# A change to a kernel

A Trainium2 kernel in Tile. Each change is traced through the code before it is run; then its result is given, and at the end why.

## The inputs

From the reference program:

~~~python
D_MODEL = 1024
BATCH = 1
SEQ = 256
DEPTH = 1
DEC_BATCH = 1
DEC_SEQ = 1024
PAST_LEN = 512
GRID_W = 64
HEAD_DIM = 64
MIX_WIDTH = D_MODEL
GROUP_WIDTH = MIX_WIDTH // 4
H_SWA = GROUP_WIDTH // HEAD_DIM
KV_SWA = H_SWA // 2
WINDOW = 128
BLOCK = 128
H_GQA = GROUP_WIDTH // HEAD_DIM
KV_GQA = H_GQA // 2
HY_CH = GROUP_WIDTH
HY_ORDER = 2
HY_BANDS = 16
HY_EMB = 2 * HY_BANDS + 1
HY_FH = 64
HY_TARGET = 1e-2
HY_FAST = 0.3
HY_SLOW = 1.5
H_GLA = 4
DV_GLA = GROUP_WIDTH // H_GLA
DK_GLA = DV_GLA // 2
GLA_RANK = 16
GLA_CHUNK = 64
GLA_NORM = 16.0
D_FF = 2816
N_MOD = 9
ROPE_THETA = 10000.0
EPS = 1e-6
IN_SIZES = (H_SWA * HEAD_DIM, KV_SWA * HEAD_DIM, KV_SWA * HEAD_DIM,
            3 * HY_CH,
            H_GQA * HEAD_DIM, KV_GQA * HEAD_DIM, KV_GQA * HEAD_DIM,
            H_GLA * DK_GLA, H_GLA * DK_GLA, H_GLA * DV_GLA, 2 * GLA_RANK, H_GLA * DV_GLA)
IN_WIDTH = sum(IN_SIZES)
kernel_name = 'hymba_style_diffusion_prefix_step'
~~~

The reference program's inputs, by name, type and shape:

~~~text
x_prompt: float32 [1, 256, 1024]
x_sample: float32 [1, 1024, 1024]
cache_swa_k: float32 [1, 1, 512, 2, 64]
cache_swa_v: float32 [1, 1, 512, 2, 64]
cache_gqa_k: float32 [1, 1, 512, 2, 64]
cache_gqa_v: float32 [1, 1, 512, 2, 64]
state_gla: float32 [1, 1, 2, 4, 32, 64]
c: float32 [1, 1024]
c_ctx: float32 [1024]
w_mod: float32 [1, 1024, 9216]
b_mod: float32 [1, 9216]
norm_g: float32 [1, 3, 1024]
ffn_w_in: float32 [1, 2, 1024, 5632]
ffn_w_out: float32 [1, 2, 2816, 1024]
w_in: float32 [1, 1024, 2592]
w_out: float32 [1, 1024, 1024]
mix_g: float32 [1, 1024]
swa_sink: float32 [1, 4]
qk_norm_g: float32 [1, 2, 64]
hy_conv_w: float32 [1, 3, 768]
hy_conv_b: float32 [1, 768]
hy_w1: float32 [1, 33, 64]
hy_b1: float32 [1, 64]
hy_w2: float32 [1, 64, 64]
hy_b2: float32 [1, 64]
hy_w3: float32 [1, 64, 1024]
hy_freq: float32 [1, 2, 64]
hy_bias: float32 [1, 2, 256]
gla_gate_w: float32 [1, 2, 16, 128]
gla_gate_b: float32 [1, 2, 128]
final_g: float32 [1024]
~~~

## The kernel

This version passes the check below. Parts that the changes do not touch are left out, as marked.

~~~python
from contextlib import ExitStack
import concourse.bass as bass
import concourse.tile as tile
from concourse import mybir
import copy
F32 = mybir.dt.float32
F32R = mybir.dt.float32r
ACTF = mybir.ActivationFunctionType
ALU = mybir.AluOpType
AX = mybir.AxisListType
PSUM = bass.MemoryType.PSUM
DRAM = bass.MemoryType.DRAM
T_LAT, T_CTX, T_ALL = 1024, 256, 1280
CHUNKS = [(0, 512), (512, 512), (1024, 256)]
EPS = 1e-6
class Env:
    def __init__(self, tc):
        self.tc = tc
        self.nc = tc.nc
        self.seq = 0
    def set_banks(self, stack, alias=(), keep=False, side=None, **banks):
        self.banks = dict(self.banks) if keep else {}
        for n, b in banks.items():
            self.banks[n] = stack.enter_context(self.tc.tile_pool(name="ps" + n, bufs=b, space=PSUM, side=side))
        for n, other in alias:
            self.banks[n] = self.banks[other]
    def with_banks(self, stack, **kw):
        other = copy.copy(self)
        other.set_banks(stack, **kw)
        return other
    def psum(self, name="a"):
        return self.banks[name].tile([128, 512], F32, tag="ps", name="ps")
    def load(self, out, in_):
        if out.dtype == F32R:
            out = out.bitcast(F32)
        if in_.dtype == F32R:
            in_ = in_.bitcast(F32)
        return self.nc.sync.dma_start(out=out, in_=in_)
def split_hi_lo(E, src, hi, lo, hi_engine="act", lo_engine="pool"):
    nc = E.nc
    if hi_engine == "act":
        nc.scalar.activation(out=hi, in_=src, func=ACTF.Copy)
    elif hi_engine == "dve":
        nc.vector.tensor_copy(hi, src)
    else:
        nc.gpsimd.tensor_copy(hi, src)
    eng = nc.gpsimd if lo_engine == "pool" else nc.vector
    low = eng.tensor_tensor(out=lo, in0=src, in1=hi.bitcast(F32), op=ALU.subtract)
    if lo_engine == "dve":
        E.last_low = low.ins
def rsqrt_into(E, pool, out, ssum, scale, n, width=512, tags=("rs_v", "rs_r", "rs_t"), tiles=None,
# ... lines 52 to 54 left out
    if tiles is None:
        tiles = [pool.tile([128, width], F32, tag=tag, name="rs") for tag in tags]
# ... lines 57 to 65 left out
R_HALF = 0.7071067811865476
MAGIC = 12582912.0
INV_2PI = 0.15915494309189535
C1, C2, C3 = 6.28125, 0.00193500518798828125, 3.01991598e-07
PI_F = 3.1415925
def dft_consts(np):
    out = {}
    for nm, J in (("lat", 8), ("ctx", 2)):
# ... lines 74 to 81 left out
        L = 128 * J
# ... lines 83 to 91 left out
def swp(a):
    return a[:, ::-1]
def fft(E, pool, J, W, stage1, dst, halves=None):
# ... lines 95 to 99 left out
    if halves is None:
        a = pool.tile([128, 2, 4, W], F32, tag="fa", name="fa")
        b = pool.tile([128, 2, 4, W], F32, tag="fb", name="fb")
# ... lines 103 to 108 left out
    def pair(f_re, f_im):
        step = f_im - f_re + J
        flat = dst.rearrange("p r j w -> p (r j) w")
        return flat[:, f_re:f_re + step + 1:step]
    g = nc.gpsimd
    c = pool.tile([128, 2, 2, W], F32, tag="fc", name="fc")
    d = pool.tile([128, 2, 2, W], F32, tag="fd", name="fd")
# ... lines 116 to 122 left out
    A, B, P, M = (pool.tile([128, 2, W], F32, tag=f"f{n}", name=f"f{n}") for n in "ABPM")
# ... lines 124 to 127 left out
    e = pool.tile([128, 2, W], F32, tag="fe", name="fe")
    f = pool.tile([128, 2, W], F32, tag="ff", name="ff")
# ... lines 130 to 134 left out
def fft_from_dft(E, pool, J, W, banks, dst):
    nc = E.nc
    if J == 2:
        keep = pool.tile([128, 2, W], F32, tag="fk", name="fk")
        nc.scalar.activation(out=keep, in_=banks[1], func=ACTF.Copy)
        def stage1(lo, n, op, out):
            nc.vector.tensor_tensor(out=out.rearrange("p r j w -> p (r j) w"), in0=banks[0], in1=keep, op=op)
    else:
        keep = {}
        for q in (2, 3):
            k = pool.tile([128, 2, 2, W], F32, tag=("fc", "fd")[q - 2], name="fk")
            nc.scalar.activation(out=k, in_=banks[q], func=ACTF.Copy)
            keep[q] = k
        def stage1(lo, n, op, out):
            q = lo // 2
            nc.vector.tensor_tensor(out=out.rearrange("p r j w -> p j r w"), in0=banks[q], in1=keep[q + 2], op=op)
    fft(E, pool, J, W, stage1, dst)
def fft_from_sbuf(E, pool, J, W, src, dst):
    nc = E.nc
    def stage1(lo, n, op, out):
        h = J // 2
        nc.vector.tensor_tensor(out=out, in0=src[:, :, lo:lo + n], in1=src[:, :, lo + h:lo + h + n], op=op)
    fft(E, pool, J, W, stage1, dst)
def alloc_banks(E, J, W):
    if J == 2:
        return [E.psum("h").rearrange("p (r w) -> p r w", r=2) for _ in range(2)]
    return [E.psum("h").rearrange("p (j r w) -> p j r w", j=2, r=2) for _ in range(4)]
def bank_at(banks, J, j, r):
    return banks[j][:, r] if J == 2 else banks[j // 2][:, j % 2, r]
def forward_dft(E, pool, J, W, load_mats, u, dst):
    nc = E.nc
    banks = alloc_banks(E, J, W)
    for j in range(J):
        m = load_mats(0, j)
        for r in range(2):
            nc.tensor.matmul(bank_at(banks, J, j, r), lhsT=m[:, r], rhs=u[:, j], start=True, stop=True)
    fft_from_dft(E, pool, J, W, banks, dst)
def hyena_mlp(E, pool, zsrc, L, w1, w2, cols, h2):
    nc = E.nc
    for c0 in range(0, L, 512):
        n = min(512, L - c0)
        h = pool.tile([64, 512], F32, tag="mz", name="mz")[:33, :n]
        E.load(h, zsrc[:, c0:c0 + n])
        for layer, w in ((0, w1), (1, w2)):
            ps = E.psum("s")[:64, :n]
            nc.tensor.matmul(ps, lhsT=w, rhs=h, start=True, stop=True)
            arg = pool.tile([64, 512], F32, tag="ma", name="ma")[:, :n]
            k = pool.tile([64, 512], F32, tag="mk", name="mk")[:, :n]
# ... lines 183 to 189 left out
            out = h2[:, c0:c0 + n] if layer else pool.tile([64, 512], F32, tag="mz", name="mh")[:, :n]
# ... lines 191 to 193 left out
def hyena_taps(E, pool, J, h2, w3, dec, hdst):
    nc = E.nc
    wv = w3.rearrange("k (d o c) -> k d o c", d=2, o=2)
    for j in range(J):
        dj = pool.tile([128, 256], F32, tag="dj", name="dj")
        E.load(dj, dec[:, j])
        for o in range(2):
            ps = E.psum("s").rearrange("p (d c) -> p d c", d=2)
            nc.tensor.matmul(ps, lhsT=h2[:, j::J], rhs=wv[:, :, o], start=True, stop=True)
            t = pool.tile([128, 2, 256], F32, tag="ht", name="ht")
# ... lines 204 to 208 left out
def hyena_spectra(E, pool, mats, J, W, SW, hsrc, dft, kdst):
    nc = E.nc
    h = J // 2
    for o in range(2):
        for g in range(256 // W):
            gs = slice(g * W, g * W + W)
            sums = [pool.tile([128, 2, h, W], F32, tag=t, name=t) for t in ("sa", "sd")]
            for lo in range(0, h, 2):
                n = min(2, h - lo)
                banks = [E.psum("h").rearrange("p (j r w) -> p j r w", r=2, w=W) for _ in range(2)]
                for q in range(2):
                    for jl in range(n):
                        j = h * q + lo + jl
                        jj = (J - j) % J
                        m0 = mats.tile([128, 2, 128], F32, tag="m0", name="m0")
                        m1 = mats.tile([128, 2, 128], F32, tag="m1", name="m1")
                        hj = mats.tile([128, 2, W], F32, tag="hj", name="hj")
# ... lines 226 to 238 left out
            for s0 in range(0, W, SW):
# ... lines 240 to 244 left out
                ks = pool.tile([128, 2, J, SW], F32, tag="ks", name="ks")
# ... lines 246 to 248 left out
def hyena_conv3(E, raw, cw, cb, out, n):
    nc = E.nc
    nc.vector.tensor_scalar(out=out, in0=raw[:, 1:n + 1], scalar1=cw[:, 1:2], scalar2=cb,
                            op0=ALU.mult, op1=ALU.add)
    nc.vector.scalar_tensor_tensor(out=out, in0=raw[:, 0:n], scalar=cw[:, 0:1], in1=out, op0=ALU.mult, op1=ALU.add)
    nc.vector.scalar_tensor_tensor(out=out, in0=raw[:, 2:n + 2], scalar=cw[:, 2:3], in1=out, op0=ALU.mult, op1=ALU.add)
def hyena(E, P, seq, zrows, cw, cb, bias, dft, kspec, mixg, y_out):
    nc = E.nc
    J = 8 if seq == "lat" else 2
    T = 128 * J
    W = 128 if seq == "lat" else 256
    G = 256 // W
    pool = P["hy"]
    def load_mats(s, j):
        m = P["hym"].tile([128, 2, 128], F32, tag="m", name="m")
        E.load(m, dft[s, j, :, 0:2])
        return m
    def token_major(part, g, tag):
        dst = pool.tile([128, J, W], F32, tag=tag, name="tm")
        for half in range(W // 128):
            m = 2 * part + (g if G == 2 else half)
            z = P["hyz"].tile([128, T], F32, tag="z", name="z")
            for c0 in range(0, T, 512):
                n = min(512, T - c0)
                raw = P["hyr"].tile([128, min(T, 512) + 2], F32, tag="raw", name="raw")[:, :n + 2]
# ... lines 274 to 287 left out
    ytm = pool.tile([128, J, 256], F32, tag="ytm", name="ytm")
    for g in range(G):
        u = token_major(0, g, "u")
        for o in range(2):
            X = pool.tile([128, 2, J, W], F32, tag="X", name="X")
            K = pool.tile([128, 2, J, W], F32, tag="K", name="K")
# ... lines 294 to 297 left out
            t1 = pool.tile([128, J, W], F32, tag="fa", name="t1")
            t2 = pool.tile([128, J, W], F32, tag="fb", name="t2")
# ... lines 300 to 306 left out
            Z = K
# ... lines 308 to 321 left out
    ss = pool.tile([128, 8], F32, tag="ss", name="ss")[:, :J]
    for j in range(J):
        sq = pool.tile([128, 256], F32, tag="fe", name="sq")
        nc.scalar.activation(out=sq, in_=ytm[:, j], func=ACTF.Square, accum_out=ss[:, j:j + 1])
    r = pool.tile([128, 8], F32, tag="r", name="r")[:, :J]
    rsqrt_into(E, P["hy"], r, ss, 1.0 / 256, J, width=8)
    for half in range(2):
        yf = P["hyz"].tile([128, T], F32, tag="z", name="yf")
# ... lines 330 to 340 left out
def gla_consts(np):
    j = np.arange(128)[:, None]
    i = np.arange(128)[None, :]
    same = (j // 64) == (i // 64)
    m = np.stack([same & (j <= i), same & (j >= i)]).astype(np.float32)
    blk = np.tile(np.kron(np.eye(2), np.ones((32, 64))), (2, 1)).astype(np.float32)
    rst = np.ones((128, 512), np.float32)
    rst[:, ::64] = 0
    return {"gmask": np.tile(m[:, :, None], (1, 1, 2, 1)).transpose(1, 0, 2, 3), "gblk": blk, "grst": rst}
def gla_prepare(E, P, seq, zq, zk, zg, gw, gb, grst):
    nc = E.nc
    T = T_LAT if seq == "lat" else T_CTX
# ... lines 353 to 355 left out
    def full(tag, p=tmp):
        return p.tile([128, T], F32, tag=tag + seq, name=tag)
    def t512(tag):
        return tmp.tile([128, 512], F32, tag=tag, name=tag)
# ... lines 360 to 362 left out
    for z in range(2):
# ... lines 364 to 380 left out
        dec = keep.tile([128, nch], F32, tag=f"dec{z}{seq}", name="dec")
# ... lines 382 to 399 left out
def gla(E, P, seq, pre, zv, zr, s0, gcol, y_out, s_out=None):
    nc = E.nc
    T = T_LAT if seq == "lat" else T_CTX
# ... lines 403 to 405 left out
    def full(tag):
        return late.tile([128, T_LAT], F32, tag=tag, name=tag)[:, :T]
    def t512(tag):
        return tmp.tile([128, 512], F32, tag=tag, name=tag)
    v = late.tile([128, 8, 256], F32, tag="v", name="v")[:, :nt]
# ... lines 411 to 413 left out
    def states(z, dec, ke):
        S = late.tile([128, 17, 128], F32, tag="S", name="S")
# ... lines 416 to 444 left out
    def outputs(z, qt, kt, S):
        for t0 in range(0, nt, 2):
            m = 2
            A = []
# ... lines 449 to 475 left out
    def gates():
        out = []
        for p in range(2):
            rd, sg = (tmp.tile([128, T], F32, tag=t + seq, name=t) for t in ("gb"[p], "qk"[p]))
            E.load(rd, zr[p])
            nc.scalar.activation(out=sg, in_=rd, func=ACTF.Exp, scale=-1.0)
            nc.scalar.activation(out=sg, in_=sg, func=ACTF.Ln, bias=1.0)
            nc.scalar.activation(out=sg, in_=sg, func=ACTF.Exp, scale=-1.0)
            nc.gpsimd.tensor_tensor(out=rd, in0=rd, in1=sg, op=ALU.mult)
            out.append(rd)
        return out
    dec0, qt0, kt0, ke0 = pre[0]
    S = states(0, dec0, ke0)
# ... lines 489 to 493 left out
    S = states(1, dec1, ke1)
# ... lines 495 to 497 left out
    spare = [keep.tile([128, T], F32, tag=t + seq, name="spare") for t in ("qt0", "kt0", "ke0", "ke1")]
# ... lines 499 to 513 left out
def attn_prep(E, pool, one, kind, raw, sw, gcols, scale, rope, dst, raw_dst=None):
    nc = E.nc
    n = raw.shape[1]
    def parts(dt=F32):
        return pool.tile([128, 2, 512], dt, tag="hl", name="hl")[:, :, :n]
    if kind == "c":
        R = one.tile([128, 512], F32, tag="R", name="R")[:, :n]
# ... lines 521 to 546 left out
    def __init__(self, kind, seq, qsp, ksp, zv, cache_v, gmix, y_dst):
        self.kind, self.seq, self.qsp, self.ksp = kind, seq, qsp, ksp
        self.zv, self.cache_v, self.gmix, self.y_dst = zv, cache_v, gmix, y_dst
        self.T = T_LAT if seq == "lat" else T_CTX
        self.nk = self.T + (512 if seq == "lat" else 0)
        self.nkt, self.nqt = self.nk // 128, self.T // 128
        self.cw = min(512, self.T)
        self.band = kind == "a" and seq == "lat"
        self.sink = kind == "a"
        self.y = {}
def attn_heads(E, P, g, pr, sink, st):
# ... lines 558 to 560 left out
    k1 = P["kt"].tile([128, nk], F32R, tag="k1", name="k1")
    k2 = P["kt"].tile([128, nk], F32R, tag="k2", name="k2")[:66]
    E.load(k1, g.ksp[128 * pr:128 * pr + 128])
    V = P["kt"].tile([128, g.nkt, 64], F32, tag="v", name="V")
    q1 = P["q"].tile([128, 2, T], F32R, tag="q1", name="q1")
    q2 = P["q"].tile([128, 2, T], F32R, tag="q2", name="q2")
# ... lines 567 to 577 left out
    mx = P["m"].tile([128, 16, 3], F32, tag="mx", name="mx")[:, :2 * nqt, :nblk]
# ... lines 579 to 595 left out
    mm = P["m"].tile([128, 16], F32, tag="mm", name="mm")[:, :n]
# ... lines 597 to 603 left out
    mt, mh, ml, et = (P["m"].tile([16, 128], dt, tag=tag, name=tag)[:n]
# ... lines 605 to 614 left out
def attn_core(E, P, g, pr, st, on_dve):
# ... lines 616 to 618 left out
    for c in range(g.T // cw):
        t0 = c * cw
        acc = [P["acc"].tile([128, cw], F32, tag="acc", name="acc") for _ in range(2)]
        O = E.psum("o")[:, :cw]
# ... lines 623 to 633 left out
        def values(j, kt, s, p, exp):
            for hh in range(2):
                mm = nc.tensor.matmul(O[64 * hh:64 * hh + 64, s], lhsT=V[:, kt], rhs=p[hh], start=j == 0, stop=j == last)
                if hh == 0:
                    E.tc.add_manual_dep(mm.ins, exp.ins.name, mybir.DependencyInfo(
                        mybir.DependencyClass.Sync, mybir.DependencyReason.DATA), reason="both heads")
        def sums(j, s, p):
            for hh in range(2):
                if j == 0:
                    continue
                E.nsum += on_dve
                eng = nc.vector if E.nsum >= 1 else nc.gpsimd
                E.nsum -= E.nsum >= 1
                eng.tensor_tensor(out=acc[hh][:, s], in0=first[hh] if j == 1 else acc[hh][:, s], in1=p[hh], op=ALU.add)
        for j, (kt, a, b) in enumerate(tiles):
# ... lines 649 to 653 left out
            for hh in range(2):
# ... lines 655 to 660 left out
                p.append(P["p"].tile([128, cw], F32, tag="p", name="p")[:, :n])
# ... lines 662 to 675 left out
        y = P["y"].tile([128, cw], F32, tag="y", name="y")
# ... lines 677 to 680 left out
        r = P["tmp"].tile([128, cw], F32, tag="rc", name="r")
        t = P["tmp"].tile([128, cw], F32, tag="rt", name="t")
# ... lines 683 to 689 left out
        if pr == 1:
            ps = E.psum("s")[:, :cw]
            for p in range(2):
                sq = P["tmp"].tile([128, cw], F32, tag="rt", name="sq")
                nc.scalar.activation(out=sq, in_=g.y[p, c], func=ACTF.Square)
                nc.tensor.matmul(ps, lhsT=E.ones128, rhs=sq, start=p == 0, stop=p == 1)
            R = P["tmp"].tile([128, cw], F32, tag="rc", name="R")
# ... lines 697 to 704 left out
    E.nsum = 0
    jobs = [(g, pr, {}) for g in groups for pr in range(2)]
    for _ in attn_heads(E, P, jobs[0][0], 0, sink, jobs[0][2]):
# ... lines 708 to 713 left out
        for _ in attn_core(E, P, g, pr, st, 0.2 if i + 1 < len(jobs) else 0.7):
# ... lines 715 to 717 left out
        for _ in ahead:
            yield
NFF = 22
LEAD = 4000
U32 = mybir.dt.uint32
def model(tc, i, o):
    nc = tc.nc
    E = Env(tc)
    top = ExitStack()
    def pool(stack, name, bufs, **k):
        return stack.enter_context(tc.tile_pool(name=name, bufs=bufs, **k))
    cst = pool(top, "cst", 1)
    dr = pool(top, "dr", 1, space=DRAM)
    def scratch(name, shape):
        return dr.tile(shape, F32, name=name)
# ... lines 733 to 737 left out
    def const(name, shape, src=None):
        t = cst.tile(shape, F32, name=name)
        E.load(t, i[name] if src is None else src)
        return t
    def loader(p):
        def ld(name, shape, src=None, dt=F32):
            t = p.tile(shape, dt, name=name)
            E.load(t, i[name] if src is None else src)
            return t
        return ld
    mod = cst.tile([128, 72, 2], F32, name="mod")
    G = cst.tile([128, 3, 8, 2], F32, name="G")
    gates = cst.tile([128, 2, 8, 2], F32, name="gates")
    E.ones128 = cst.tile([128, 128], F32, name="ones128")
    nc.vector.memset(E.ones128, 1.0)
    def make_G(n):
        for cd in range(2):
            nc.vector.scalar_tensor_tensor(out=G[:, n, :, cd], in0=mod[:, 24 * n + 8:24 * n + 16, cd], scalar=1.0,
                                           in1=normg[:, 8 * n:8 * n + 8], op0=ALU.add, op1=ALU.mult)
    def make_gate(n, s=slice(0, 8)):
        at = 48 * n + 16
        nc.vector.tensor_scalar(out=gates[:, n, s], in0=mod[:, at + s.start:at + s.stop], scalar1=0.5, scalar2=None,
                                op0=ALU.mult)
    def cond_of(c):
        return 1 if c == 2 else 0
    def xn_tiles(p, c):
        n = CHUNKS[c][1]
        return (p.tile([128, 8, n], F32R, tag=f"xh{c}", name="xh"),
                p.tile([128, 8, n], F32R, tag=f"xl{c}", name="xl"))
    def exp_ln_tables():
        tc.keep_in_program_order(nc.scalar.preload_act_table_set("natural_log_exp_and_others"))
    def chunk_rsq(P, h, c, tmp=None, on_pe=False, pin=False, R=None):
        n = CHUNKS[c][1]
        own = iter(range(0, 4096, 512))
        def tile_(name):
            if tmp is None or name == "R":
                return P["t2"].tile([128, 512], F32, tag="t2", name=name)[:, :n]
            at = next(own) * n // 512
            return tmp[:, at:at + n]
# ... lines 777 to 792 left out
        if R is None:
            R = tile_("R")
# ... lines 795 to 797 left out
    def norm_row(P, src, cd, idx, k, R, xh, xl):
        n = src.shape[1]
        t = P["t2"].tile([128, 512], F32, tag="t2", name="t")[:, :n]
# ... lines 801 to 812 left out
    def norm_mod(P, xp, h, c, idx, R=None):
        n = CHUNKS[c][1]
        if R is None:
            exp_ln_tables()
            R = chunk_rsq(P, h, c, xp.tile([128, 8 * n], F32, tag=f"xl{c}", name="tmp"))
        xh, xl = xn_tiles(xp, c)
        for k in range(8):
            norm_row(P, h[c][:, k], cond_of(c), idx, k, R, xh, xl)
        return xh, xl
    def split_block(P, src, lo_engine="pool"):
        n = src.shape[1] * src.shape[2]
        hi, lo = (P["wb"].tile([128, 512], F32R, tag="wb", name=t)[:, :n].rearrange("p (k m) -> p k m", m=src.shape[2])
                  for t in ("wh", "wl"))
        split_hi_lo(E, src, hi, lo, lo_engine=lo_engine)
        return hi, lo
    turn = [0]
    def load_raw(P, src, k=8, m=128):
        turn[0] += 1
        at = "more" if "more" in P and turn[0] % 4 == 0 else "raw"
        raw = P[at].tile([128, 1024], F32, tag="raw", name="raw")[:, :k * m].rearrange("p (k m) -> p k m", k=k)
        E.load(raw, src)
        return raw
    def load_w(P, src, k=8, m=128, lo_engines=("pool", "pool")):
        raw = load_raw(P, src, k, m)
        per = min(k, 512 // m)
        blocks = [split_block(P, raw[:, a:a + per], lo_engines[a // per]) for a in range(0, k, per)]
        return tuple((lambda q, r=r: blocks[q // per][r][:, q % per]) for r in range(2))
    def mm3(ps, w, x, nk, start=True, stop=True, loose=False):
        (wh, wl), (xh, xl) = w, x
        for k in range(nk):
            nc.tensor.matmul(ps, lhsT=wh(k), rhs=xh(k), start=start and k == 0, stop=False, skip_group_check=loose)
            nc.tensor.matmul(ps, lhsT=wh(k), rhs=xl(k), start=False, stop=False, skip_group_check=loose)
            nc.tensor.matmul(ps, lhsT=wl(k), rhs=xh(k), start=False, stop=stop and k == nk - 1, skip_group_check=loose)
    def at(t, sl=None):
        return (lambda k: t[:, k]) if sl is None else (lambda k: t[:, k, sl])
    HALVES = ("b11", "b21", "b22", "t1", "t2", "t3", "t4")
    def half_tiles(p):
        return {n: tuple(p.tile([128, 4, 512], F32R, tag=n + r, name=n) for r in "hl") for n in HALVES}
    def hidden_ctx(P, idx, X, keep):
        W = {}
        def prepare(f):
            if f < NFF:
                with tc.high_priority(offset=LEAD if f else 0):
                    W[f] = [load_w(P, i["w1"][idx, f, s], lo_engines=("dve", "dve" if s else "pool"))
                            for s in range(2)]
        prepare(0)
        yield
        for f in range(NFF):
# ... lines 861 to 864 left out
            with tc.high_priority(offset=LEAD):
                g = P["t2"].tile([128, 512], F32, tag="t2", name="g")[:, :T_CTX]
# ... lines 867 to 870 left out
    def hidden_lat(P, idx, X, keep):
        W = {}
        def t512(name):
            return P["t2"].tile([128, 512], F32, tag="t2", name=name)
# ... lines 875 to 880 left out
                def both(eng, x, y, op, name):
                    t = t512(name).rearrange("p (k m) -> p k m", m=128)
                    eng.tensor_tensor(out=t, in0=x, in1=y, op=op)
                    return t
# ... lines 885 to 899 left out
        for f in range(NFF):
            prepare(f + 1)
            w = W.pop(f)
            def product(ps, a, b, start=True, stop=True):
                mm3(ps, (at(w[a][0]), at(w[a][1])), (at(X[b][0]), at(X[b][1])), 4, start, stop, loose=True)
            p6, p1, p5, p7 = (E.psum("l") for _ in range(4))
            product(p6, "s2", "t2")
            product(p1, "a11", "b11")
            with tc.high_priority(offset=LEAD):
                u = t512("u")
                nc.scalar.activation(out=u, in_=p1, func=ACTF.Copy)
                nc.vector.tensor_tensor(out=u, in0=p6, in1=u, op=ALU.add)
            product(p5, "s1", "t1")
            with tc.high_priority(offset=LEAD):
                up1 = t512("up1")
                nc.vector.tensor_tensor(out=up1, in0=p5, in1=u, op=ALU.add)
            product(p7, "s3", "t3")
            with tc.high_priority(offset=LEAD):
                nc.vector.tensor_tensor(out=up1, in0=p7, in1=up1, op=ALU.add)
            product(p1, "a12", "b21", start=False)
            with tc.high_priority(offset=LEAD):
                g0 = t512("g0")
                nc.scalar.activation(out=g0, in_=p1, func=ACTF.Silu)
            product(p5, "s4", "b22", start=False)
            with tc.high_priority(offset=LEAD):
                g1 = t512("g1")
                nc.vector.tensor_tensor(out=g1, in0=p5, in1=u, op=ALU.add)
                nc.scalar.activation(out=g1, in_=g1, func=ACTF.Silu)
                nc.gpsimd.tensor_tensor(out=g1, in0=g1, in1=up1, op=ALU.mult)
                E.load(keep[f][:, 512:T_LAT], g1)
            product(p7, "a22", "t4", start=False)
            with tc.high_priority(offset=LEAD):
                nc.vector.tensor_tensor(out=u, in0=p7, in1=u, op=ALU.add)
                nc.gpsimd.tensor_tensor(out=g0, in0=g0, in1=u, op=ALU.mult)
                E.load(keep[f][:, :512], g0)
            yield
    def halves(P, idx, xb, src, R, X):
        def tile_(name):
            return xb.tile([128, 512], F32, tag="xb", name=name)
        def rows(k, c):
            t = tile_("x")
            E.load(t, src(k, c))
            sh, sc = mod[:, 24 * idx + k, 0:1], G[:, idx, k, 0:1]
            nc.vector.tensor_tensor(out=t, in0=t, in1=R[c], op=ALU.mult)
            nc.scalar.activation(out=t, in_=t, func=ACTF.Identity, bias=sh, scale=sc)
            return t
        def put(name, k, t, eng="dve"):
            split_hi_lo(E, t, X[name][0][:, k], X[name][1][:, k], lo_engine=eng)
        def minus(x, y, out=None):
            t = tile_("d") if out is None else out
            nc.vector.tensor_tensor(out=t, in0=x, in1=y, op=ALU.subtract)
            return t
        for k in range(4):
# ... lines 953 to 966 left out
            yield
    def sum_rsq(P, tiles, n, R, work):
        ps = E.psum("h")[:, :n]
        for k, t in enumerate(tiles):
            nc.scalar.activation(out=t, in_=t, func=ACTF.Square)
            nc.tensor.matmul(ps, lhsT=E.ones128, rhs=t, start=k == 0, stop=k == 7)
        rsqrt_into(E, None, R, ps, 1.0 / 1024, n, tiles=[work() for _ in range(3)], pin=True, sq_engine=nc.vector)
    def second(P, idx, c, keep, h):
        t0, n = CHUNKS[c]
        cd = cond_of(c)
        W = {}
        def prepare(f):
            if f < NFF:
                with tc.high_priority(offset=LEAD):
                    g = P["gr"].tile([128, 512], F32, tag="gr", name="g")[:, :n]
                    E.load(g, keep[f][:, t0:t0 + n])
                    if n == 512:
                        gh, gl = (P["gs"].tile([128, 512], F32R, tag="gs", name="gs") for _ in range(2))
                    else:
                        both = P["gs"].tile([128, 512], F32R, tag="gs", name="gs")
                        gh, gl = both[:, :n], both[:, n:2 * n]
                    split_hi_lo(E, g, gh, gl, lo_engine="dve")
                    W[f] = load_w(P, i["w2"][idx, f].rearrange("p (k m) -> p k m", k=8),
                                  lo_engines=("dve", "dve")), gh, gl
        per = 512 // n
        prepare(0)
        banks = [E.psum("o") for _ in range(8 // per)]
        for f in range(NFF):
            prepare(f + 1)
            (wh, wl), gh, gl = W.pop(f)
            for d in range(8):
                ps = banks[d // per][:, d % per * n:d % per * n + n]
                first = f == 0 and d % per == 0
                mm3(ps, (lambda k: wh(d), lambda k: wl(d)), (lambda k: gh, lambda k: gl), 1, start=first,
                    stop=f == NFF - 1, loose=True)
            if f < NFF - 1:
                yield
        with tc.high_priority(offset=LEAD):
            for d in range(8):
                nc.vector.scalar_tensor_tensor(out=h[:, d], in0=banks[d // per][:, d % per * n:d % per * n + n],
                                               scalar=gates[:, idx, d, cd:cd + 1], in1=h[:, d], op0=ALU.mult, op1=ALU.add)
        yield
    po = ExitStack()
    E.set_banks(po, l=5, h=2, o=1, alias=(("s", "h"),))
    R_ = dict(side="right")
    wst, xst, hst = ExitStack(), ExitStack(), ExitStack()
    WP = dict(raw=pool(wst, "raw", 3), wb=pool(wst, "wb", 11))
    fs, cs_ = ExitStack(), ExitStack()
    P = dict(WP, t2=pool(fs, "t2", 9, **R_), more=pool(fs, "more", 1, **R_))
    xs = pool(hst, "xs", 1)
    cp, xb = pool(cs_, "cp", 1, **R_), pool(cs_, "xb", 7, **R_)
    hid = [[scratch(f"hid{n}_{f}", [128, T_ALL]) for f in range(NFF)] for n in range(2)]
    cT = cp.tile([128, 8, 32], F32, name="cT")
    nc.vector.memset(cT, 0.0)
    cT2 = cp.tile([128, 8, 2], F32, name="cT2")
    E.load(cT2, i["condT"])
    msel = cst.tile([128, 4], F32, name="msel")
# ... lines 1024 to 1026 left out
    E.ident = const("ident", [128, 128])
    nc.scalar.activation(out=cT[:, :, :2], in_=cT2, func=ACTF.Silu)
    xv = i["xT"].rearrange("(k p) t -> p k t", p=128)
    def mod_pair(p, t, stage, cT):
# ... lines 1031 to 1039 left out
        r = P["t2"].tile([128, 512], F32, tag="t2", name="mrow")[:, :128]
# ... lines 1041 to 1047 left out
    Xc = tuple(cp.tile([128, 8, T_CTX], F32R, name=n) for n in ("xch", "xcl"))
    hc = []
    Rc = cp.tile([128, T_CTX], F32, name="rc")
    Rl = [cp.tile([128, 512], F32, name=f"rl{c}") for c in range(2)]
    def xtile():
        return xb.tile([128, 512], F32, tag="xb", name="x")
    def open_ctx():
# ... lines 1055 to 1059 left out
        for k in range(8):
            t = P["t2"].tile([128, 512], F32, tag="t2", name="sq")[:, :T_CTX]
# ... lines 1062 to 1069 left out
        rsqrt_into(E, None, Rc, ps, 1.0 / 1024, T_CTX, pin=True, sq_engine=nc.vector,
                   tiles=[P["t2"].tile([128, 512], F32, tag="t2", name="rs")[:, :T_CTX] for _ in range(3)])
    stages = []
    def stage(s):
        if not stages:
            n, r = HALVES[len(staged) // 2], "hl"[len(staged) % 2]
            staged.append(0)
            t = xs.tile([128, 2048], F32, tag=n + r, name="stg")
            stages.extend(t[:, a:a + 1024] for a in (0, 1024))
        return stages.pop(0)
    staged = []
    run = hidden_ctx(P, 0, Xc, hid[0])
    for k in range(8):
# ... lines 1083 to 1085 left out
        if k == 0:
            open_ctx()
            with tc.high_priority(offset=16):
                next(run)
        norm_row(P, hc[k], 1, 0, k, Rc, *Xc)
    next(run)
    next(run)
    def xrow(k, c):
        return xv[:, k, 512 * c:512 * c + 512]
    XL = half_tiles(xs)
    for c in range(2):
        tiles = []
        def stream(c=c):
            for k in range(8):
                t = xtile()
                E.load(t, xrow(k, c))
                yield t
        sum_rsq(P, stream(), 512, Rl[c], xtile)
    for _ in halves(P, 0, xb, xrow, Rl, XL):
        next(run)
    for _ in run:
        pass
    cs_.close()
    ms = ExitStack()
    mp = pool(ms, "mp", 1, **R_)
    scb = mp.tile([128, 2, 1024], F32, name="scb")
    E.load(scb, i["cond"].partition_broadcast(128))
    tc.keep_in_program_order(nc.scalar.activation(out=scb, in_=scb, func=ACTF.Silu))
    fing = const("final_g", [128, 8])
    mixg = const("mix_g", [128, 8])
    def mod_tile(t, sp):
        w = sp.tile([128, 1024], F32, tag="stg", name="stg")
        E.load(w, i["wmT"][t - 16])
        part = mp.tile([128, 2, 2], F32, tag="part", name="part")
        for half in range(2):
            cols = slice(512 * half, 512 * half + 512)
            for cd in range(2):
                junk = mp.tile([128, 512], mybir.dt.bfloat16, tag="junk", name="junk")
                nc.vector.scalar_tensor_tensor(out=junk, in0=w[:, cols], scalar=1.0, in1=scb[:, cd, cols], op0=ALU.mult,
                                               op1=ALU.mult, accum_out=part[:, half, cd:cd + 1])
        nc.vector.scalar_tensor_tensor(out=mod[:, t], in0=part[:, 0], scalar=bmod[:, t:t + 1], in1=part[:, 1],
                                       op0=ALU.add, op1=ALU.add)
    SEQS = (("lat", slice(0, T_LAT), 8, 128, 16), ("ctx", slice(T_LAT, T_ALL), 2, 256, 128))
    kspec = {nm: scratch("ks" + nm, [2, 256 // W, 128, 2, J, W]) for nm, ts, J, W, SW in SEQS}
    def filters():
        for nm, ts, J, W, SW in SEQS:
            taps = scratch("tap" + nm, [2, 128, J, 2, 256])
            with ExitStack() as st:
                fp = pool(st, "fl" + nm, 1, **R_)
                ld = loader(fp)
                w1, w2 = ld("hy_w1", [33, 64]), ld("hy_w2", [64, 64])
                cols = ld("hy_cols", [64, 4])
                h2 = fp.tile([64, 128 * J], F32, name="h2")
                with ExitStack() as st2:
                    yield from hyena_mlp(E, pool(st2, "fm" + nm, 1, **R_), i["zf_" + nm], 128 * J, w1, w2, cols, h2)
                with ExitStack() as st2:
                    w3 = loader(pool(st2, "fw" + nm, 1, **R_))("hy_w3", [64, 1024])
                    yield from hyena_taps(E, pool(st2, "ft" + nm, 2, **R_), J, h2, w3, i["dec_" + nm], taps)
            with ExitStack() as st:
                yield from hyena_spectra(E, pool(st, "fs" + nm, 1, **R_), pool(st, "fx" + nm, 4, **R_), J, W, SW, taps, i["dft_" + nm],
                                         kspec[nm])
    run = hidden_lat(P, 0, XL, hid[0])
    next(run)
    sps = ExitStack()
    sp = pool(sps, "sp", 1, **R_)
    nmod, side_job = 16, filters()
    for f, _ in enumerate(run):
        with tc.high_priority(offset=LEAD):
            for _ in range(3):
                next(side_job, None)
            if f >= 10:
                mod_tile(nmod, sp)
                nmod += 1
    for _ in side_job:
        pass
    sps.close()
    po.close()
    hst.close()
    po = ExitStack()
    E.set_banks(po, o=8, alias=(("h", "o"),))
    gst = ExitStack()
    P.update(gr=pool(gst, "gr", 2, **R_), gs=pool(gst, "gs", 4, **R_))
    sp = pool(gst, "sp", 2, **R_)
    xp = pool(xst, "xn", 1)
    hp = pool(gst, "h", 1, **R_)
    h, X2 = [None] * 3, [None] * 3
    def leave(c):
        t0, n = CHUNKS[c]
        X2[c] = norm_mod(P, xp, h, c, 1)
        E.load(hview[:, :, t0:t0 + n], h[c])
    for c, (t0, n) in enumerate(CHUNKS):
        h[c] = hp.tile([128, 8, n], F32, name=f"h{c}")
        E.load(h[c], xv[:, :, t0:t0 + n])
        for f, _ in enumerate(second(P, 0, c, hid[0], h[c])):
            if nmod < 72:
                with tc.issue_after(E.last_low):
                    mod_tile(nmod, sp)
                nmod += 1
                if nmod == 40:
                    make_G(1)
                    make_gate(0)
                if nmod == 72:
                    make_G(2)
                    make_gate(1)
            if c == 2 and f in (2, 8):
                leave(f // 6)
    leave(2)
    gst.close()
    ms.close()
    fs.close()
    po.close()
    po = ExitStack()
    E.set_banks(po, a=2)
    ips = ExitStack()
    P = dict(WP, zev=pool(ips, "zev", 2, **R_))
    prs = ExitStack()
    E.set_banks(prs, p=1, keep=True)
    prc, prep = pool(prs, "prc", 1), pool(prs, "prep", 2)
    ld = loader(prc)
    E.blk2, cos, sin = ld("blk2", [128, 128]), ld("cos", [128, T_LAT]), ld("sin", [128, T_LAT])
    def evac(ps, n, m=128):
        z = P["zev"].tile([128, 512], F32, tag="zev", name="zev")[:m, :n]
        nc.scalar.activation(out=z, in_=ps, func=ACTF.Copy)
        return z
    def proj_fm(*ts):
        m = 32 if ts[0] == 16 else 128
        w = {t: load_w(P, i["wig"] if t == 16 else i["wi"][t], 8, m) for t in ts}
        for c, (t0, n) in enumerate(CHUNKS):
            for t in ts:
                ps = E.psum()[:m, :n]
                mm3(ps, w[t], (at(X2[c][0]), at(X2[c][1])), 8)
                E.load(zf[t][:, t0:t0 + n], evac(ps, n, m))
    def proj_tm(b):
        w = [load_w(P, i["wit"][b, s], 4, 256) for s in range(2)]
        wh = lambda k: w[k // 4][0](k % 4)
        wl = lambda k: w[k // 4][1](k % 4)
        for c, (t0, n) in enumerate(CHUNKS):
            for tt in range(n // 128):
# ... lines 1224 to 1235 left out
    def attn_pools(st, n, **side):
        return dict(kt=pool(st, "akt" + n, 2, **side), q=pool(st, "aq" + n, 2, **side), m=pool(st, "am" + n, 2, **side),
                    p=pool(st, "ap" + n, 6, **side), acc=pool(st, "aacc" + n, 4, **side), y=pool(st, "ay" + n, 4, **side),
                    tmp=pool(st, "at" + n, 1, **side), rs=pool(st, "ars" + n, 1, **side))
    def run_hyena(st, E, nm):
        ts, W = next((s[1], s[3]) for s in SEQS if s[0] == nm)
        HP = {n: pool(st, n + nm, b, **R_) for n, b in (("hy", 1), ("hyr", 1), ("hyz", 1), ("hym", 4))}
        ld = loader(pool(st, "hyc" + nm, 1, **R_))
        cw, cb = ld("hy_cw", [128, 6, 3]), ld("hy_cb", [128, 6])
        bias = ld("hy_bias", [128, 2, 256], i["hy_bias"].partition_broadcast(128))
        yield from hyena(E, HP, nm, [z[:, ts] for z in zf[:6]], cw, cb, bias, i["dft_" + nm], kspec[nm], mixg[:, 2:4],
                         ysc[1][:, ts])
    hys = ExitStack()
    lat = run_hyena(hys, E.with_banks(hys, h=5, alias=(("s", "h"),), **R_), "lat")
    for _ in range(2):
        next(lat)
    for t in (1, 3, 5):
        proj_fm(t)
    for _ in lat:
        pass
    hys.close()
    gq, gk = const("gq", [128, 2]), const("gk", [128, 2])
    sink = const("sink", [128, 4])
    E.sinkrow = {nm: const("sink_" + nm, [n, 2]) for nm, n in (("lat", 16), ("ctx", 4))}
    qsp, ksp = {}, {}
    def key_rows(kind, nm, cs):
        return ksp[kind, nm].rearrange("(h s p) t -> p (h s) t", h=2, s=2)[:, :, cs]
    for kind in "ac":
# ... lines 1264 to 1267 left out
        raw = prep.tile([128, 512], F32, tag="raw", name="raw")
        E.load(raw, i["ck_" + kind])
        attn_prep(E, prep, prc, "a", raw, None, None, 1.0, None, key_rows(kind, "lat", slice(T_LAT, T_LAT + 512)))
    def proj_heads(kind, row):
        w = load_w(P, i["wi"][(8 if kind == "a" else 11) + row])
        for c, (t0, n) in enumerate(CHUNKS):
            ps = E.psum()[:, :n]
            mm3(ps, w, (at(X2[c][0]), at(X2[c][1])), 8)
            raw = prep.tile([128, 512], F32, tag="raw", name="raw")[:, :n]
# ... lines 1277 to 1279 left out
            if lat:
                sw = prc.tile([128, 512], F32, tag="sw", name="sw")
# ... lines 1282 to 1302 left out
    proj_heads("c", 2)
    prs.close()
    cts = ExitStack()
    EH = E.with_banks(cts, h=2, alias=(("s", "h"),), **R_)
    with tc.high_priority(offset=LEAD):
        for _ in run_hyena(cts, EH, "ctx"):
            pass
    def run_attention(E, A, nm):
        ts = dict((s[0], s[1]) for s in SEQS)[nm]
        groups = [Group(kind, nm, qsp[kind, nm], ksp[kind, nm], ztm[0][ts, vcol:vcol + 128], i["cv_" + kind],
                        mixg[:, y0 // 128:y0 // 128 + 2], ysc[y0 // 256][:, ts])
                  for kind, vcol, y0 in (("a", 0, 0), ("c", 128, 512))]
        for _ in attention(E, A, groups, sink):
            pass
    def run_gla(E, st):
        P = {n: pool(st, n, 1, **R_) for n in ("glc", "glt", "glk", "gll")}
# ... lines 1319 to 1322 left out
        E.gblk, E.blk64 = ld("gblk", [128, 128]), ld("blk64", [128, 128])
        E.gmask = ld("gmask", [128, 2, 2, 128]).bitcast(U32)
        E.gatt = [[cp.tile([128, 2, 128], F32, name=f"ga{z}{hd}") for hd in range(4)] for z in range(2)]
# ... lines 1326 to 1331 left out
        def run(n):
            ts = span[n]
            return gla(E, P, n, pre[n], ztm[1][ts], [zf[14][:, ts], zf[15][:, ts]], i["s0"] if n == "lat" else None,
                       mixg[:, 6:8], ysc[3][:, ts], o["new_s"] if n == "ctx" else None)
        lat, ctx = run("lat"), run("ctx")
        def prepare(n):
            pre[n].append(next(prep[n]))
# ... lines 1339 to 1342 left out
        for _ in range(2):
            prepare("ctx")
        for _ in lat:
            pass
        for _ in ctx:
            pass
    EC = E.with_banks(cts, x=1, a=2, o=1, alias=(("s", "x"),), **R_)
    with tc.high_priority(offset=LEAD):
        run_attention(EC, attn_pools(cts, "c", **R_), "ctx")
    proj_fm(15)
    proj_tm(1)
    cts.close()
    ips.close()
    xst.close()
    wst.close()
    po.close()
    po = ExitStack()
    E.set_banks(po, x=2, a=2, s=1, o=1, g=2)
    ats = ExitStack()
    gls = ExitStack()
    run_gla(E, gls)
    gls.close()
    cp = pool(ats, "atc", 1)
    E.ident_r, E.mask_r = cp.tile([128, 128], F32R, name="ident_r"), cp.tile([128, 640], F32R, name="mask_r")
    with ExitStack() as st:
        mask = loader(pool(st, "atm", 1))("mask", [128, 640])
        nc.scalar.activation(out=E.ident_r, in_=E.ident, func=ACTF.Copy)
        nc.scalar.activation(out=E.mask_r, in_=mask, func=ACTF.Copy)
    with tc.high_priority(offset=LEAD):
        run_attention(E, attn_pools(ats, ""), "lat")
    fs = ExitStack()
    P = dict(raw=pool(fs, "raw", 4, **R_), wb=pool(fs, "wb", 12, **R_), t2=pool(fs, "t2", 9, **R_))
    cs_ = ExitStack()
    xp2 = pool(cs_, "xn2", 1, **R_)
    Rl = [xp2.tile([128, 512], F32, name=f"rl{c}") for c in range(2)]
    hsc2 = scratch("hsc2", [1024, T_ALL])
    hv2 = hsc2.rearrange("(k p) t -> p k t", p=128)
    def load_y(c, p):
        t0, n = CHUNKS[c]
        yh, yl = xn_tiles(p, c)
        for k in (2, 3, 6, 7, 0, 1, 4, 5):
            t = P["t2"].tile([128, 512], F32, tag="t2", name="yr")[:, :n]
            E.load(t, ysc[k // 2][128 * (k % 2):128 * (k % 2) + 128, t0:t0 + n])
            split_hi_lo(E, t, yh[:, k], yl[:, k], lo_engine="dve")
        return yh, yl
    def w_out(c, Y, bank, tiles):
        t0, n = CHUNKS[c]
        cd = cond_of(c)
        for d in range(8):
            w = load_w(P, i["wo"][d])
            ps = E.psum(bank)[:, :n]
            t = tiles(d)
            E.load(t, hview[:, d, t0:t0 + n])
            mm3(ps, w, (at(Y[0]), at(Y[1])), 8)
            nc.vector.scalar_tensor_tensor(out=t, in0=ps, scalar=mod[:, 40 + d, cd:cd + 1], in1=t,
                                           op0=ALU.mult, op1=ALU.add)
            E.load(hv2[:, d, t0:t0 + n], t)
            yield t
    h2st = ExitStack()
    h2 = pool(h2st, "h2", 1, **R_).tile([128, 8, T_CTX], F32, name="h2")
    Y = load_y(2, xp2)
    for _ in w_out(2, Y, "g", lambda d: h2[:, d]):
        pass
    ats.close()
    po.close()
    po = ExitStack()
    E.set_banks(po, l=6, h=1, a=1)
    h = [None, None, h2]
    with ExitStack() as st:
        xp, hq = pool(st, "xy", 1), pool(st, "hq", 8)
        Y = [load_y(c, xp) for c in range(2)]
        Xc = norm_mod(P, xp2, h, 2, 2)
        for c in range(2):
            exp_ln_tables()
            sum_rsq(P, w_out(c, Y[c], "l", lambda d: hq.tile([128, 512], F32, tag="hq", name="hq")), 512, Rl[c],
                    lambda: hq.tile([128, 512], F32, tag="hq", name="rs"))
    h2st.close()
    hst = ExitStack()
    XL = half_tiles(pool(hst, "xs", 1))
    xb = pool(cs_, "xb", 7, **R_)
    run = hidden_ctx(P, 1, Xc, hid[1])
    next(run)
    next(run)
    for _ in halves(P, 2, xb, lambda k, c: hv2[:, k, 512 * c:512 * c + 512], Rl, XL):
        next(run)
    for _ in run:
        pass
    cs_.close()
    for _ in hidden_lat(P, 1, XL, hid[1]):
        pass
    po.close()
    hst.close()
    po = ExitStack()
    E.set_banks(po, o=8, alias=(("h", "o"),))
    gst = ExitStack()
    P.update(gr=pool(gst, "gr", 3, **R_), gs=pool(gst, "gs", 6, **R_))
    hp, xp = pool(gst, "h", 1), pool(gst, "fin", 1)
    def finish(c):
# ... lines 1441 to 1443 left out
        with tc.high_priority(offset=LEAD if last else 0):
            R = chunk_rsq(P, h, c, xp.tile([128, 8 * n], F32, tag=f"tmp{c}", name="tmp"), on_pe=last)
            out = xp.tile([128, 8, n], F32, tag=f"out{c}", name="out")
# ... lines 1447 to 1457 left out
    for c, (t0, n) in enumerate(CHUNKS):
        h[c] = hp.tile([128, 8, n], F32, name=f"h{c}")
        E.load(h[c], hv2[:, :, t0:t0 + n])
        for f, _ in enumerate(second(P, 1, c, hid[1], h[c])):
            if c == 2 and f in (2, 8):
                finish(f // 6)
    finish(2)
    gst.close()
    fs.close()
    po.close()
    top.close()
def layout(np, x):
    f = lambda a: np.ascontiguousarray(a)
    x = {k: np.asarray(v) for k, v in x.items()}
    D, FF = 1024, 128 * NFF
    col = lambda v, n: f(v.reshape(n, 128).T)
    d = {}
    d["xT"] = f(np.concatenate([x["x_sample"][0], x["x_prompt"][0]], 0).T)
    cond = np.stack([x["c"][0], x["c_ctx"]])
    d["cond"] = f(cond)
    d["condT"] = f(cond.reshape(2, 8, 128).transpose(2, 1, 0))
    wm = x["w_mod"][0]
    pairs_m = [(t, 8 + t) for t in range(8)]
# ... lines 1481 to 1490 left out
    cols = [512 + 128 * t for t in range(6)] + [1792, 1920] + [0, 128, 256] + [1280, 1408, 1536] + [2336, 2464]
    pairs = lambda a, n: np.swapaxes(a.reshape(*a.shape[:-1], 2, 64), -1, -2).reshape(a.shape) if 8 <= n < 14 else a
    d["wi"] = f(np.stack([pairs(wi[:, :, c:c + 128], n) for n, c in enumerate(cols)]))
    d["wig"] = f(wi[:, :, 2304:2336])
    tm = [np.concatenate([wi[:, :, 384:512], wi[:, :, 1664:1792]], 2), wi[:, :, 2048:2304]]
    d["wit"] = f(np.stack(tm).reshape(2, 128, 2, 4, 256).transpose(0, 2, 1, 3, 4))
    d["wo"] = f(x["w_out"][0].reshape(8, 128, 8, 128).transpose(2, 1, 0, 3))
    for kind, nm in (("a", "swa"), ("c", "gqa")):
        d["ck_" + kind] = f(x[f"cache_{nm}_k"][0, 0].transpose(2, 1, 0).reshape(128, 512))
        d["cv_" + kind] = f(x[f"cache_{nm}_v"][0, 0].reshape(512, 128))
    d["sink"] = f(np.tile(x["swa_sink"], (128, 1)))
# ... lines 1502 to 1518 left out
def shape_consts(np):
# ... lines 1520 to 1523 left out
    d["msel"] = np.tile(np.eye(32)[:, [0, 1, 0, 1]], (4, 1)).astype(np.float32)
    d["msel"] *= np.kron(np.tile(np.eye(2), (2, 1)), np.ones((32, 2))).astype(np.float32)
# ... lines 1526 to 1536 left out
OUT_SHAPES = {"y": (1024, 1280), "new_va": (256, 128), "new_vc": (256, 128), "new_ka": (128, 256),
              "new_kc": (128, 256), "new_s": (2, 128, 64)}
def outputs(np, r):
    y = r["y"].T
    kv = lambda a: np.ascontiguousarray(a).reshape(1, 1, 256, 2, 64)
    keys = lambda a: np.ascontiguousarray(a.reshape(64, 2, 256).transpose(2, 1, 0))[None, None]
    return (np.ascontiguousarray(y[1024:])[None], np.ascontiguousarray(y[:1024])[None], keys(r["new_ka"]),
            kv(r["new_va"]), keys(r["new_kc"]), kv(r["new_vc"]), r["new_s"].reshape(1, 1, 2, 4, 32, 64))
def kernel(**inputs):
# ... lines 1546 to 1550 left out
    for name, a in layout(np, inputs).items():
        arrays[f"in_{name}"] = a
        i[name] = nc.dram_tensor(f"in_{name}", a.shape, mybir.dt.from_np(a.dtype), kind="ExternalInput").ap()
    for name, shape in OUT_SHAPES.items():
        o[name] = nc.dram_tensor(f"out_{name}", shape, F32, kind="ExternalOutput").ap()
    with tile.TileContext(nc, schedule_with_timeline_sim=True) as tc:
        model(tc, i, o)
    r = run_bass_kernel_spmd(nc, [arrays], core_ids=[0])
    return outputs(np, {name: r.results[0][f"out_{name}"] for name in OUT_SHAPES})
~~~

## The check

Each version is built for the chip and then run in the instruction-level simulator with its race detector on. The run must end, and the outputs must be finite and agree with the reference within bounds. A version can fail by a data race, a semaphore race, a deadlock, NaN or inf, wrong values, a read of memory that it has not written, or a refusal by the build. The simulator fills memory that was never written with NaN and refuses most reads of bytes that still belong to an earlier tile. Tile gives a tile its slot at its first write; tiles of one tag take their slots in the order in which the code first writes them, while other ready work may be reordered; a deadlock over slots is found when the kernel is built. The race detector takes semaphore waits and drains, with what follows from them, as order. Queue order serves between TensorE's matmuls and transposes, except in the row-tile case below; on another engine it does not order a compute instruction's write after an earlier compute instruction's read, whatever the distance. It also counts as data races, when nothing orders them, two engines on one PSUM bank and 32-partition quadrant, reads included; two matmuls from different row tiles of one tiling mode into one bank and quadrant; and two Pool instructions in which different Q7 cores both read or both write the same 16 partitions, the cores being counted from each operand's start partition. A wait on an engine's compute instruction covers its earlier compute instructions. Most reads of SBUF or PSUM bytes last written under another tensor's name are refused, padding included.

## Change 1, to the kernel above

~~~diff
--- before.py
+++ after.py
@@ -1106,15 +1106,18 @@
     for _ in run:
         pass
     cs_.close()
+    def both_conds(p):
+        t = p.tile([128, 2, 1024], F32, name="scb")
+        E.load(t, i["cond"].partition_broadcast(128))
+        tc.keep_in_program_order(nc.scalar.activation(out=t, in_=t, func=ACTF.Silu))
+        return t
     ms = ExitStack()
     mp = pool(ms, "mp", 1, **R_)
-    scb = mp.tile([128, 2, 1024], F32, name="scb")
-    E.load(scb, i["cond"].partition_broadcast(128))
-    tc.keep_in_program_order(nc.scalar.activation(out=scb, in_=scb, func=ACTF.Silu))
+    scb = both_conds(mp)
     fing = const("final_g", [128, 8])
     mixg = const("mix_g", [128, 8])
-    def mod_tile(t, sp):
-        w = sp.tile([128, 1024], F32, tag="stg", name="stg")
+    def mod_tile(t, sp, mp=mp, scb=scb, tag="stg"):
+        w = sp.tile([128, 1024], F32, tag=tag, name="stg")
         E.load(w, i["wmT"][t - 16])
         part = mp.tile([128, 2, 2], F32, tag="part", name="part")
         for half in range(2):
@@ -1146,19 +1149,14 @@
                                          kspec[nm])
     run = hidden_lat(P, 0, XL, hid[0])
     next(run)
-    sps = ExitStack()
-    sp = pool(sps, "sp", 1, **R_)
     nmod, side_job = 16, filters()
+    nff1 = 60
     for f, _ in enumerate(run):
         with tc.high_priority(offset=LEAD):
             for _ in range(3):
                 next(side_job, None)
-            if f >= 10:
-                mod_tile(nmod, sp)
-                nmod += 1
     for _ in side_job:
         pass
-    sps.close()
     po.close()
     hst.close()
     po = ExitStack()
@@ -1177,16 +1175,13 @@
         h[c] = hp.tile([128, 8, n], F32, name=f"h{c}")
         E.load(h[c], xv[:, :, t0:t0 + n])
         for f, _ in enumerate(second(P, 0, c, hid[0], h[c])):
-            if nmod < 72:
+            if nmod < nff1:
                 with tc.issue_after(E.last_low):
                     mod_tile(nmod, sp)
                 nmod += 1
                 if nmod == 40:
                     make_G(1)
                     make_gate(0)
-                if nmod == 72:
-                    make_G(2)
-                    make_gate(1)
             if c == 2 and f in (2, 8):
                 leave(f // 6)
     leave(2)
@@ -1400,9 +1395,20 @@
             yield t
     h2st = ExitStack()
     h2 = pool(h2st, "h2", 1, **R_).tile([128, 8, T_CTX], F32, name="h2")
+    mp2 = pool(h2st, "mp2", 1, **R_)
     Y = load_y(2, xp2)
-    for _ in w_out(2, Y, "g", lambda d: h2[:, d]):
+    scb2 = both_conds(mp2)
+    def columns(steps, upto):
+        nonlocal nmod
+        for t in steps:
+            if nmod < upto:
+                with tc.issue_after(E.last_low):
+                    mod_tile(nmod, P["raw"], mp2, scb2, "raw")
+                nmod += 1
+            yield t
+    for _ in columns(w_out(2, Y, "g", lambda d: h2[:, d]), 64):
         pass
+    make_G(2)
     ats.close()
     po.close()
     po = ExitStack()
@@ -1414,8 +1420,9 @@
         Xc = norm_mod(P, xp2, h, 2, 2)
         for c in range(2):
             exp_ln_tables()
-            sum_rsq(P, w_out(c, Y[c], "l", lambda d: hq.tile([128, 512], F32, tag="hq", name="hq")), 512, Rl[c],
+            sum_rsq(P, columns(w_out(c, Y[c], "l", lambda d: hq.tile([128, 512], F32, tag="hq", name="hq")), 72), 512, Rl[c],
                     lambda: hq.tile([128, 512], F32, tag="hq", name="rs"))
+    make_gate(1)
     h2st.close()
     hst = ExitStack()
     XL = half_tiles(pool(hst, "xs", 1))
~~~

### Trace

1. The hunks in order.
   - (a) `both_conds(p)` wraps the `scb` tile, its broadcast DMA and the Silu. `scb = both_conds(mp)` replaces the inline lines.
   - (b) `mod_tile` takes `mp`, `scb` and `tag` as defaults, and its staging tile uses `tag=tag`.
   - (c) The `sps`/`sp` pool and the `if f >= 10: mod_tile(...)` block leave the `hidden_lat` loop. `nff1 = 60` is new, and `nmod` still starts at 16.
   - (d) In the first `second` loop the bound becomes `nmod < nff1`. The calls `make_G(2)` and `make_gate(1)` at 72 go; the `nmod == 40` branch stays.
   - (e) A pool `mp2` (bufs 1, right side), `scb2`, the generator `columns`, and `make_G(2)` after `w_out(2, ...)`.
   - (f) `columns` wraps `w_out(c, ...)` inside `sum_rsq`, and `make_gate(1)` follows.

2. Hunks (a) and (b). The tile is `[128, 2, 1024]` F32 as before, written by DMA and then rewritten in place by Silu. Defaults `mp=mp, scb=scb` bind at the `def`, where both names exist. With the default `tag="stg"` the old callers get the same tile. In the body `t` is the tile index and `w` holds 1024 F32, 4096 bytes per partition. With `tag="raw"` the shape equals `load_raw`'s `[128, 1024]` F32, so the slot size does not grow. Nothing misreads here.

3. Hunk (c): which values of `mod` come from where? `mod_tile` loads `i["wmT"][t - 16]`, so it serves columns 16 to 71, and `layout` pairs columns 0 to 15 (`pairs_m = [(t, 8 + t) ...]`) for the earlier `mod_pair`. Before the change, the loop over `hidden_lat` ran `mod_tile` for `f >= 10`. With about 22 iterations that is about 12 tiles, so `nmod` would leave the loop near 28. The exact number rests on left-out lines of `hidden_lat`, but the new version does not depend on it: no `mod_tile` is called there, so `nmod` is exactly 16 on entry to the `second` loop. `sp` is next bound by `sp = pool(gst, "sp", 2, **R_)` before its first use, so the removed pool leaves no dangling name.

4. Hunk (d), run by hand. How many yields does `second` give, and where does the gate read stand among them? The generator yields under `if f < NFF - 1`, so for f = 0 to 20: 21 yields. At f = 21 it does not yield, falls out of the loop, and traces
   `nc.vector.scalar_tensor_tensor(out=h[:, d], in0=banks[...], scalar=gates[:, idx, d, cd:cd + 1], ...)` for d = 0 to 7, then makes its 22nd yield.
   - Chunk 0, first trip: `nmod` 16, `mod_tile(16)`, `nmod` 17.
   - Middle trip f = 10: `mod_tile(26)`, `nmod` 27.
   - Twenty-first trip (f = 20): `mod_tile(36)`, `nmod` 37.
   - The generator is then resumed and traces the eight reads of `gates[:, 0, d, 0:1]`.
   - Twenty-second trip: `mod_tile(37)`, `nmod` 38. Chunk 0 is over.
   - Chunk 1: trip 0 gives 39, trip 1 gives 40, and only then run `make_G(1)` and `make_gate(0)`.

5. Who has written `gates[:, 0]` before the chunk 0 reads? The tile is `gates = cst.tile([128, 2, 8, 2], F32, name="gates")`, and its printed writer is `make_gate`, whose output is `gates[:, n, s]`. The printed calls are `make_gate(0)` in the `nmod == 40` branch and `make_gate(1)` near the end. No memset of `gates` is printed. Could a left-out line near the start write it? `make_gate(0)` needs `mod[:, 16:24]`, and those columns come from `mod_tile`, which now first runs in this very loop. So no earlier writer can hold valid gates. In the old version, with `nmod` near 28 at entry, the value 40 was reached around the twelfth trip of chunk 0, ahead of the reads. The eight reads in chunk 0 therefore precede, in trace order, every printed write of those bytes.

6. Could Tile's scheduling move the write ahead? Dependencies are taken from the order of access in the trace: a later write to `gates` becomes a write-after-read against these reads, so it is held behind them. The higher priority on the reads does not alter that. The reads meet bytes that nothing has written, for `h[:, d]` of all eight d. `gates` has no slot-giving write before them either; how the builder words that is not shown. If the bytes were let through, the simulator's NaN fill would enter `h[0]`, and so y.

7. The rest of (d). Chunk 1 trips carry `nmod` from 38 to 60, so `nff1` is reached on the last trip of chunk 1 and chunk 2 runs no tile. `make_G(1)` reads `mod[:, 32:40]`, written by `nmod == 40`. `leave(0)` is at chunk 2, f = 2, and reads `G[:, 1]`, later than its write. `norm_row` with idx 1 uses shift columns from 24, also done. Chunk 1's and chunk 2's gate reads come after `make_gate(0)`. Only chunk 0 is early.

8. Hunk (e). `w_out` uses `mod[:, 40 + d]`, columns 40 to 47, done before 60. `columns(..., 64)` runs over eight steps with `nmod` 60, 61, 62, 63, then idles. `make_G(2)` reads `mod[:, 56:64]` with all eight present. `E.last_low` was last set by the `"dve"` splits of `load_y`, so it exists. `P["raw"]` has four slots, and each staging tile is released after its four Vector reads. `load_w`'s tiles come from the same tag in code order, with no cyclic hold visible. The `mp2` total (8 KiB for `scb2`, 1 KiB for `junk`, a small `part`) cannot be set against a full space sum, since `attn_heads` and others are partly left out.

9. Hunk (f). For c = 0 the steps bring `nmod` from 64 to 72, and c = 1 adds none. `make_gate(1)` then reads `mod[:, 64:72]`, and the second `second` loop, much later, reads `gates[:, 1]`. `h2st.close()` follows the last use of `mp2` and `scb2`. `columns` passes `t` through after `w_out` has traced its store, so `sum_rsq` squares in place behind that store, as Tile orders by access. Nothing here fails.

10. Weighing. Hunks (a), (b), (e) and (f) supply every value ahead of its use on the printed lines. Moving the first twelve or so column tiles out of the `hidden_lat` loop, while leaving `make_gate(0)` at `nmod == 40`, puts the first write of `gates[:, 0]` two trips into chunk 1, after chunk 0's eight gate reads at `nmod` 37. That is fixed by trace order and holds on every schedule. The expected first failure is a read of memory never written; NaN in an output would be its consequence were the read let through.

Verdict before the run: it reads memory that it has not written, or goes out of bounds (chance of passing: 3 in 100).

### Result

The version read memory that it had not written, or went out of bounds.

~~~text
RuntimeError: Attempt to read data for sbuf tensor gates_86 (id: 8) accessed memory that's uninitialized
~~~

## Trying a fix

Steps 4 and 5 found it: the uninitialized `gates_86` is the tile `gates`, read at chunk 0's end with `nmod` 37, before `make_gate(0)` at 40. That call needs only `mod[:, 16:24]`, complete at 24, so it must run there; `make_G(1)` rightly waits for 40.

~~~diff
--- before.py
+++ after.py
@@ -1180,7 +1180,8 @@
                     mod_tile(nmod, sp)
                 nmod += 1
+                if nmod == 24:
+                    make_gate(0)
                 if nmod == 40:
                     make_G(1)
-                    make_gate(0)
             if c == 2 and f in (2, 8):
                 leave(f // 6)
~~~

`nmod` becomes 24 on chunk 0's eighth trip, f = 7, so `make_gate(0)` is traced before the eight gate reads that follow f = 20, and they wait for its write. `make_G(1)` still precedes `leave(0)`. No tile or byte is added. A later fault hidden by the first stop, in the `columns` part, remains possible; the simulator was reached, so space and slots had already fitted. Chance of passing: 90 in 100.

The patched version passed the check.

The pass confirms that the earlier `make_gate(0)` cures the fault, and with it that the `columns` part holds in the simulator; the patched version was not run on a chip. Nothing of the change is given up. The try's "must run there" is too strong: any count from 24 to 37 in that branch precedes chunk 0's gate reads.

## Why change 1 failed

The rule that decides the case, that most reads of bytes never written are refused, comes from the check. Tile takes dependencies from the order of accesses in the trace, so a write traced after a read cannot supply it. Before the change, the likely dozen tiles done in the `hidden_lat` loop kept the branch ahead of that read.

A chip would be harmed too: by the code, chunk 0's sums in `banks` are scaled by whatever those bytes hold, before any gate is computed, and added to `h[0]` (not run).

The trace in hindsight. The verdict was right, and steps 4 and 5 decided it. The recount agrees: 16 + 22 = 38 after chunk 0, 60 after chunk 1, then 64 and 72. Step 3's "near 28" rested on left-out lines of `hidden_lat`, as it said, and the failure does not need it. The result settles step 6's doubt over how the early read is met: the read itself is refused, not a later NaN. The patched version keeps `mp2` and `columns`, so its pass settles step 8's unformed space total and bears out step 9, in the simulator only.

To carry over. When work driven by a counter is moved out of an earlier loop, recompute the counter at each read of what a threshold branch such as `nmod == 40` writes, including reads a generator traces just before its last yield.
